# Expert loop: the down-weight remainder work moves to another engine, with the tensor engine's order reworked around it

A Trainium2 kernel in raw Bass, reviewed for correctness before it was run.

## The reference

~~~python
import jax, jax.numpy as jnp
from jax import lax
import numpy as np
D_MODEL = 1024
BATCH = 1
SEQ = 2048
DEPTH = 1
CHUNK = 64
D_MIX = D_MODEL
ATTN_WIDTH = D_MIX // 2
HEAD_DIM = 64
N_HEADS = ATTN_WIDTH // HEAD_DIM
N_KV_HEADS = 2
GQA_GROUP = N_HEADS // N_KV_HEADS
WINDOW = 128
WINDOW_CHUNKS = WINDOW // CHUNK
ROPE_THETA = 500000.0
ROPE_DIM = HEAD_DIM // 4
POOL_WIDTH = D_MIX - ATTN_WIDTH
POOL_WINDOWS = (2, 4, 8, 16)
POOL_GROUP = POOL_WIDTH // len(POOL_WINDOWS)
KV_WIDTH = N_KV_HEADS * HEAD_DIM
IN_COLS = ATTN_WIDTH + 2 * KV_WIDTH + POOL_WIDTH
N_EXPERTS = 128
EXPERT_DIM = 256
TOP_K = 8
N_EXPERT_GROUPS = 8
TOPK_GROUPS = 4
ROUTED_SCALE = 2.5
SHARED_DIM = EXPERT_DIM
EXPERT_BLOCK = 128
EPS = 1e-6
N_MOD = 6
kernel_name = "hybrid_swa_sink_pool_moe_adaln_block"
def rmsnorm(x, g):
    xf = x.astype(jnp.float32)
    y = xf * lax.rsqrt(jnp.mean(xf * xf, axis=-1, keepdims=True) + EPS)
    return (y * g.astype(jnp.float32)).astype(x.dtype)
def modulate(h, shift, scale):
    return h * (1 + scale[:, None, :]) + shift[:, None, :]
def partial_rope(t, pos):
    half = ROPE_DIM // 2
    inv = jnp.power(ROPE_THETA, -jnp.arange(half, dtype=jnp.float32) * 2.0 / ROPE_DIM)
    ang = pos.astype(jnp.float32)[..., None] * inv
    cos = jnp.cos(ang)[:, :, None, :]
    sin = jnp.sin(ang)[:, :, None, :]
    t1, t2, rest = t[..., :half], t[..., half:ROPE_DIM], t[..., ROPE_DIM:]
    return jnp.concatenate([t1 * cos - t2 * sin, t2 * cos + t1 * sin, rest], axis=-1)
def sink_window_attention(q, k, v, sinks):
    B, S = q.shape[0], q.shape[1]
    NC = S // CHUNK
    qb = q.reshape(B, NC, CHUNK, N_KV_HEADS, GQA_GROUP, HEAD_DIM)
    def band(t):
        t = t.reshape(B, NC, CHUNK, N_KV_HEADS, HEAD_DIM)
        tp = jnp.pad(t, ((0, 0), (WINDOW_CHUNKS - 1, 0), (0, 0), (0, 0), (0, 0)))
        return jnp.concatenate([tp[:, j:j + NC] for j in range(WINDOW_CHUNKS)], axis=2)
    kb, vb = band(k), band(v)
    s = jnp.einsum('bnqkgd,bnskd->bnkgqs', qb, kb) * (HEAD_DIM ** -0.5)
    key_chunk = (jnp.arange(NC)[:, None] - (WINDOW_CHUNKS - 1)
                 + (jnp.arange(WINDOW_CHUNKS * CHUNK) // CHUNK)[None, :])
    valid = key_chunk >= 0
    s = jnp.where(valid[None, :, None, None, None, :], s, -jnp.inf)
    sink = sinks.astype(jnp.float32).reshape(N_KV_HEADS, GQA_GROUP)[None, None, :, :, None, None]
    m = jnp.maximum(s.max(axis=-1, keepdims=True), sink)
    p = jnp.exp(s - m)
    denom = p.sum(axis=-1, keepdims=True) + jnp.exp(sink - m)
    o = jnp.einsum('bnkgqs,bnskd->bnqkgd', p / denom, vb)
    return o.reshape(B, S, N_HEADS * HEAD_DIM)
def multiscale_pool(u, pool_w, pool_scale):
    uf = u.astype(jnp.float32)
    B, S, _ = uf.shape
    csum0 = jnp.pad(jnp.cumsum(uf, axis=1), ((0, 0), (1, 0), (0, 0)))
    t = jnp.arange(S)
    outs = []
    for gi, w in enumerate(POOL_WINDOWS):
        lo, hi = gi * POOL_GROUP, (gi + 1) * POOL_GROUP
        upper = csum0[:, 1:, lo:hi]
        lower = csum0[:, jnp.maximum(t + 1 - w, 0), lo:hi]
        cnt = jnp.minimum(t + 1, w).astype(jnp.float32)[None, :, None]
        outs.append((upper - lower) / cnt - uf[:, :, lo:hi])
    mixed = jnp.stack(outs, axis=2)
    y = jnp.einsum('bsgc,gcd->bsgd', mixed, pool_w.astype(jnp.float32)).reshape(B, S, POOL_WIDTH)
    return (y * pool_scale.astype(jnp.float32)).astype(u.dtype)
def swiglu(h, wg, wu, wd):
    return (jax.nn.silu(h @ wg) * (h @ wu)) @ wd
def moe_ffn(h, w_router, router_bias, w_gate_e, w_up_e, w_down_e, w_sh_gate, w_sh_up, w_sh_down):
    B, S, D = h.shape
    T = B * S
    hf = h.reshape(T, D)
    scores = jax.nn.sigmoid(hf.astype(jnp.float32) @ w_router.astype(jnp.float32))
    choice = scores + router_bias.astype(jnp.float32)[None, :]
    grp = choice.reshape(T, N_EXPERT_GROUPS, N_EXPERTS // N_EXPERT_GROUPS)
    grp_score = lax.top_k(grp, 2)[0].sum(axis=-1)
    _, gidx = lax.top_k(grp_score, TOPK_GROUPS)
    gmask = jax.nn.one_hot(gidx, N_EXPERT_GROUPS, dtype=jnp.float32).sum(axis=1) > 0
    emask = jnp.repeat(gmask, N_EXPERTS // N_EXPERT_GROUPS, axis=1)
    _, eidx = lax.top_k(jnp.where(emask, choice, -jnp.inf), TOP_K)
    wts = jnp.take_along_axis(scores, eidx, axis=1)
    wts = wts / wts.sum(axis=-1, keepdims=True) * ROUTED_SCALE
    TK = T * TOP_K
    R = TK + N_EXPERTS * EXPERT_BLOCK
    NB = R // EXPERT_BLOCK
    flat_e = eidx.reshape(TK)
    flat_tok = jnp.repeat(jnp.arange(T, dtype=jnp.int32), TOP_K)
    flat_w = wts.reshape(TK)
    order = jnp.argsort(flat_e, stable=True)
    se, stok, sw = flat_e[order], flat_tok[order], flat_w[order]
    counts = jnp.bincount(flat_e, length=N_EXPERTS)
    starts = jnp.cumsum(counts) - counts
    padded = (counts + EXPERT_BLOCK - 1) // EXPERT_BLOCK * EXPERT_BLOCK
    pends = jnp.cumsum(padded)
    pstarts = pends - padded
    dest = pstarts[se] + (jnp.arange(TK) - starts[se])
    row_tok = jnp.full((R,), T, dtype=jnp.int32).at[dest].set(stok)
    row_w = jnp.zeros((R,), jnp.float32).at[dest].set(sw)
    block_e = jnp.clip(jnp.searchsorted(pends, jnp.arange(NB) * EXPERT_BLOCK, side='right'),
                       0, N_EXPERTS - 1)
    hp = jnp.concatenate([hf, jnp.zeros((1, D), hf.dtype)], axis=0)
    def expert_block(args):
        tok, rw, e = args
        xs = hp[tok]
        y = swiglu(xs, w_gate_e[e], w_up_e[e], w_down_e[e])
        return (y.astype(jnp.float32) * rw[:, None]).astype(hf.dtype)
    y = lax.map(expert_block, (row_tok.reshape(NB, EXPERT_BLOCK),
                               row_w.reshape(NB, EXPERT_BLOCK), block_e))
    routed = jnp.zeros((T + 1, D), hf.dtype).at[row_tok].add(y.reshape(R, D))[:T]
    shared = swiglu(hf, w_sh_gate, w_sh_up, w_sh_down)
    return (routed + shared).reshape(B, S, D)
def hybrid_layer(x, c, positions, ada_w, ada_b, norm1_g, w_in, attn_sinks, pool_w, pool_scale,
                 w_out, norm2_g, w_router, router_bias, w_gate_e, w_up_e, w_down_e,
                 w_sh_gate, w_sh_up, w_sh_down):
    B, S, D = x.shape
    mod = jax.nn.silu(c) @ ada_w + ada_b
    shift1, scale1, gate1, shift2, scale2, gate2 = jnp.split(mod, N_MOD, axis=-1)
    h = modulate(rmsnorm(x, norm1_g), shift1, scale1)
    proj = h @ w_in
    q = proj[..., :ATTN_WIDTH]
    k = proj[..., ATTN_WIDTH:ATTN_WIDTH + KV_WIDTH]
    v = proj[..., ATTN_WIDTH + KV_WIDTH:ATTN_WIDTH + 2 * KV_WIDTH]
    u = proj[..., ATTN_WIDTH + 2 * KV_WIDTH:]
    q = partial_rope(q.reshape(B, S, N_HEADS, HEAD_DIM).astype(jnp.float32), positions)
    k = partial_rope(k.reshape(B, S, N_KV_HEADS, HEAD_DIM).astype(jnp.float32), positions)
    v = v.reshape(B, S, N_KV_HEADS, HEAD_DIM).astype(jnp.float32)
    a = sink_window_attention(q, k, v, attn_sinks).astype(x.dtype)
    p = multiscale_pool(u, pool_w, pool_scale)
    mix = jnp.concatenate([a, p], axis=-1) @ w_out
    x = x + gate1[:, None, :] * mix
    h2 = modulate(rmsnorm(x, norm2_g), shift2, scale2)
    f = moe_ffn(h2, w_router, router_bias, w_gate_e, w_up_e, w_down_e, w_sh_gate, w_sh_up, w_sh_down)
    return x + gate2[:, None, :] * f
def setup_inputs(seed: int = 0) -> dict:
    key = jax.random.key(seed)
    ks = jax.random.split(key, 24)
    nrm = lambda k, shape, s: jax.random.normal(k, shape, jnp.float32) * s
    L, D, E, F = DEPTH, D_MODEL, N_EXPERTS, EXPERT_DIM
    x = nrm(ks[0], (BATCH, SEQ, D), 1.0)
    c = nrm(ks[1], (BATCH, D), 1.0)
    offs = jax.random.randint(ks[2], (BATCH, 1), 0, 4096, dtype=jnp.int32)
    positions = (offs + jnp.arange(SEQ, dtype=jnp.int32)[None, :]).astype(jnp.int32)
    return {
        "x": x,
        "c": c,
        "positions": positions,
        "ada_w": nrm(ks[3], (L, D, N_MOD * D), 0.5 * D ** -0.5),
        "ada_b": nrm(ks[4], (L, N_MOD * D), 0.02),
        "norm1_g": 1.0 + nrm(ks[5], (L, D), 0.02),
        "w_in": nrm(ks[6], (L, D, IN_COLS), D ** -0.5),
        "attn_sinks": nrm(ks[7], (L, N_HEADS), 0.5),
        "pool_w": nrm(ks[8], (L, len(POOL_WINDOWS), POOL_GROUP, POOL_GROUP), POOL_GROUP ** -0.5),
        "pool_scale": 1.0 + nrm(ks[9], (L, POOL_WIDTH), 0.1),
        "w_out": nrm(ks[10], (L, D_MIX, D), D_MIX ** -0.5),
        "norm2_g": 1.0 + nrm(ks[11], (L, D), 0.02),
        "w_router": nrm(ks[12], (L, D, E), D ** -0.5),
        "router_bias": nrm(ks[13], (L, E), 0.01),
        "w_gate_e": nrm(ks[14], (L, E, D, F), D ** -0.5),
        "w_up_e": nrm(ks[15], (L, E, D, F), D ** -0.5),
        "w_down_e": nrm(ks[16], (L, E, F, D), F ** -0.5),
        "w_sh_gate": nrm(ks[17], (L, D, SHARED_DIM), D ** -0.5),
        "w_sh_up": nrm(ks[18], (L, D, SHARED_DIM), D ** -0.5),
        "w_sh_down": nrm(ks[19], (L, SHARED_DIM, D), SHARED_DIM ** -0.5),
        "final_g": 1.0 + nrm(ks[20], (D,), 0.02),
    }
def reference(x, c, positions, ada_w, ada_b, norm1_g, w_in, attn_sinks, pool_w, pool_scale,
              w_out, norm2_g, w_router, router_bias, w_gate_e, w_up_e, w_down_e,
              w_sh_gate, w_sh_up, w_sh_down, final_g):
    for l in range(DEPTH):
        x = hybrid_layer(x, c, positions, ada_w[l], ada_b[l], norm1_g[l], w_in[l], attn_sinks[l],
                         pool_w[l], pool_scale[l], w_out[l], norm2_g[l], w_router[l],
                         router_bias[l], w_gate_e[l], w_up_e[l], w_down_e[l],
                         w_sh_gate[l], w_sh_up[l], w_sh_down[l])
    return rmsnorm(x, final_g)
_drawn_inputs = setup_inputs
def setup_inputs(seed=0):
    import zlib
    import numpy as np
    out = dict(_drawn_inputs(seed))
    spreads = {}
    factors = {'norm1_g': 3.485, 'attn_sinks': 200.0, 'final_g': 26.835}
    for name, (base, spread) in spreads.items():
        noise = np.random.default_rng([zlib.crc32(name.encode()), seed]).standard_normal(out[name].shape)
        drawn = base * np.exp(spread * noise) if base else spread * noise
        out[name] = __import__('jax').numpy.asarray(drawn.astype(out[name].dtype))
    for name, factor in factors.items():
        out[name] = (out[name] * factor).astype(out[name].dtype)
    return out
~~~

## The kernel before

This version passed the check below.

Parts that the change does not touch are left out, as marked.

~~~python
import concourse.bass as bass
from concourse import mybir
from contextlib import ExitStack
import numpy as np
P = 128
T = 2048
D = 1024
KD = D // P
NT = T // P
HD = 64
NH = 8
QW = NH * HD
KVW = 2 * HD
PW = 512
NPG = 4
POOL_WINDOWS = (2, 4, 8, 16)
IN = QW + 2 * KVW + PW
ROT = 16
E = 128
F = 256
TOPK = 8
NG = 8
GE = E // NG
TOPG = 4
ROUTED_SCALE = 2.5
EPS = 1e-6
PAD = T
EW = 6144
SLOTS = 2
UNROLL = 8
AHEAD = 4
ACT_PER_TILE = 7
DVE_PER_TILE = 43
TAB = 3 * P
NTABS = 10
GUW = 4096
PIECE = 1024
NEG = -1e30
COLS = dict(ident=P, band0=NPG * P, band=NPG * P, bandp=NPG * P, tri=P, cum=P, iota=P, base=P,
            blk=3, after=3, start=3, shrec=2 * NT, k128=16, inv=ROT, iotag=NG, tok=NT)
AT = {}
# ... lines 42 to 45 left out
NCONST = _n
# ... lines 47 to 92 left out
def build(nc, A, out):
    f32, i32, u32, bf16 = mybir.dt.float32, mybir.dt.int32, mybir.dt.uint32, mybir.dt.bfloat16
    ALU, ACT, AX = mybir.AluOpType, mybir.ActivationFunctionType, mybir.AxisListType
    ctx = ExitStack()
    ctx.enter_context(nc.allow_non_contiguous_dma(reason="a few small vectors, columns of 4 bytes"))
    with ctx:
        def sb(name, shape, dt=f32):
            return ctx.enter_context(nc.sbuf_tensor(name, shape, dt))
        def sem(name):
            return ctx.enter_context(nc.semaphore(name))
        h2_tab = nc.dram_tensor("h2_tab", [T + P, D], f32).ap()
        acc_tab = nc.dram_tensor("acc_tab", [T + P, D], f32).ap()
        rec_tab = nc.dram_tensor("rec_tab", [(E + 1) * T, 2], i32).ap()
        row_tab = nc.dram_tensor("row_tab", [NTABS * P], i32).ap()
# ... lines 107 to 114 left out
        W = arena[:, 0:25600]
# ... lines 116 to 127 left out
        S = arena[:, 25600:42880]
        cut = [0]
        def take(*shape):
            n = int(np.prod(shape))
            a = S[:, cut[0]:cut[0] + n]
            cut[0] += n
# ... lines 134 to 152 left out
        PT = take(NH, P)
# ... lines 154 to 169 left out
        NSTRIP = 3
# ... lines 171 to 176 left out
        smallc = sb("smallc", [P, 256])
        col = lambda n, w=1: smallc[:, n:n + w]
        ssq1, v1, l1, y1, t1, r1 = (col(n) for n in range(6))
        ssq2, v2, l2, y2, t2, r2 = (col(n) for n in range(6, 12))
        smax, sden, sexp, sinv = (col(16 + 8 * n, 8) for n in range(4))
        m8g = col(48, 64)
        gs, gm8, gif, gm, gneg, m8, eif, s8 = (col(112 + 8 * n, 8) for n in range(8))
        wsum, winv = col(176), col(177)
        posf = col(184, 8)
        gsel = small[:, 0:NG * TOPG].rearrange("p (a b) -> p a b", a=NG)
        gi = sb("gi", [P, 8], u32)
        ei = sb("ei", [P, 8], u32)
        posi = sb("posi", [P, 8], i32)
        recs = sb("recs", [P, TOPK, 2])
        toki = sb("toki", [P, NT], i32)
        pos_i = sb("pos_i", [P, NT], i32)
        offi = sb("offi", [P, NTABS], i32)
        tab = cst[0:1, AT["band0"][0]:AT["band0"][0] + (NTABS + 1) * P].bitcast(i32)
        nblk_i = sb("nblk_i", [1, 2], i32)
        rec = sb("rec", [P, UNROLL, 2], i32)
        recf = rec[:, :, :].bitcast(f32)
        PB = ctx.enter_context(nc.psum_tensor("PB", [P, 8, 512], f32))
        B = [PB[:, n, :] for n in range(8)]
        names = """c_wt c_cst c_pos c_ada0 c_ada1 c_ada2 c_win c_small c_vec c_rest settled z_pool z_fill z_rec z_dve
            p_mod p_xT p_sc p_rk p_proj p_bd p_h2T p_PT p_rt p_pv p_py p_qkT p_wo
            a_c a_trig a_xT a_exp a_qk a_u a_h2T a_PT a_rt a_v a_aT a_qkT a_sq1 a_y1 a_sq2 a_y2 a_ch
            v_c v_cb v_mod v_trig v_wo v_x1 v_sub v_v1 v_v2 v_h2 v_P v_rank v_recs v_rope v_mx v_PT v_yT v_mask v_xn v_ch v_c16
            s_xin s_xres st_x1 st_h2 st_rec
            e_cnt e_nb e_cum e_off e_tab e_row e_thr
            w_gu w_dn a_hig a_hid v_spg v_spd rec_ld xg_r0 xg_r1 xg_r2 xg_r3 xg_used gu_done eg_done h_ready hT_tr hT_a hT_sb xgT_a xgT_v y_done y_v added
            f_in0 f_in1 f_in2 f_in3 f_in4 f_sq f_v f_ln f_y f_out f_st f_g f_go f_ch""".split()
        s = {n: sem(n) for n in names}
        def W8(eng, name, val):
            if isinstance(val, int) and val <= 0:
                return
            eng.wait_ge(s[name], val)
        def settle(eng):
            eng.sem_inc(s["settled"], 1)
        def ok(j):
            return not isinstance(j, int) or 0 <= j < NT
        def tiles(eng, step, chain=None, per_tile=0):
            for i in range(-2, 2):
                step(i)
            if chain:
                n0 = chain.n
            with eng.Fori(2, 14) as i:
                if chain:
                    chain.base, chain.n = eng.snap(i * per_tile + (n0 - 2 * per_tile)), 0
                step(i)
                if chain:
                    assert chain.n == per_tile, ("per tile", chain.n)
            if chain:
                chain.base, chain.n = 0, n0 + 12 * per_tile
            for i in range(14, 18):
                step(i)
        def rows(table, i):
            return table[bass.ds(i * P, P), :]
        def over(name, width, at, dt=f32):
            return nc.alloc_sbuf_tensor_at(name, [P, width], dt, offset=arena_at + 4 * at)
        RAW = over("RAW", SLOTS * EW, 0)
        WS = over("WS", 2 * SLOTS * EW, SLOTS * EW, f32r)
        WSf = WS[:, :].bitcast(f32)
        xg = [arena[:, 36864 + n * D:36864 + (n + 1) * D] for n in range(AHEAD)]
        XR = over("XR", 2 * D, 40960, f32r)
# ... lines 241 to 243 left out
        HR = over("HR", 512, 45056, f32r)
        hh, hl = (HR[:, n * F:(n + 1) * F].rearrange("p (k n) -> p k n", k=2) for n in range(2))
        hhf = HR[:, 0:F].bitcast(f32).rearrange("p (k n) -> p k n", k=2)
        hb = arena[:, 45568:45824]
        eg = arena[:, 45824:46080]
        FG = arena[:, 46080:47104]
# ... lines 250 to 255 left out
        def _(sp):
# ... lines 257 to 294 left out
            def step(i):
                if ok(i + 2) and not (isinstance(i, int) and i == -2):
                    W8(sp, "v_xn", i + 2)
                    sp.dma_start(xin, rows(A["x"][0], i + 2)).then_inc(s["s_xin"], 16)
# ... lines 299 to 308 left out
            def load(m, slot, part):
                at = slot * EW
                if isinstance(m, int) and m == 0:
                    src = lambda name: A[{"gate": "w_sh_gate", "up": "w_sh_up", "down": "w_sh_down"}[name]][0].rearrange("(k p) n -> p k n", p=P)
                else:
                    e = sp.value_load(tab[0:1, bass.ds(m + (9 * P - 1), 1)] if not isinstance(m, int) else tab[0:1, 9 * P + m - 1:9 * P + m],
                                      min_val=0, max_val=E - 1)
                    src = lambda name: A[f"w_{name}_e"][0, bass.ds(e, 1)].rearrange("a (k p) n -> p (a k) n", p=P)
                if part == "gu":
                    guv = RAW[:, at:at + GUW].rearrange("p (k a n) -> p k a n", k=KD, a=2)
                    sp.dma_start(guv[:, :, 0, :], src("gate")).then_inc(s["w_gu"], 16)
                    sp.dma_start(guv[:, :, 1, :], src("up")).then_inc(s["w_gu"], 16)
                else:
                    sp.dma_start(RAW[:, at + GUW:at + EW].rearrange("p (k n) -> p k n", k=2),
                                 src("down")).then_inc(s["w_dn"], 16)
            sp.wait_ge(s["p_proj"], NT)
            load(0, 0, "gu")
            load(0, 0, "dn")
            sp.wait_ge(s["e_off"], 1)
            sp.dma_start(row_tab.rearrange("(a p) -> p a", p=P), offi[:, :]).then_inc(s["e_row"], 16)
            sp.wait_ge(s["e_row"], 16)
            sp.dma_start(tab[:, 0:NTABS * P], row_tab.rearrange("(a n) -> a n", a=1)).then_inc(s["e_tab"], 16)
            sp.wait_ge(s["e_tab"], 16)
            sp.wait_ge(s["p_wo"], NT)
            nload = sp.value_load(nblk_i[0:1, 1:2], min_val=TOPK + 1, max_val=E + 1)
            sp.wait_ge(s["w_gu"], 32)
            load(1, 1, "gu")
            sp.wait_ge(s["w_dn"], 16)
            load(1, 1, "dn")
            with sp.Fori(1, E // SLOTS + 1) as q:
                for n in range(SLOTS):
                    m = sp.snap(q * SLOTS + n)
                    with sp.If(m < nload):
                        sp.wait_ge(s["w_gu"], m * 32)
                        settle(sp)
                        sp.wait_ge(s["v_spg"], m - 1)
                        settle(sp)
                        load(m, n, "gu")
                        sp.wait_ge(s["w_dn"], m * 16)
                        settle(sp)
                        sp.wait_ge(s["v_spd"], m - 1)
                        settle(sp)
                        load(m, n, "dn")
            sp.wait_ge(s["w_gu"], nload * 32)
            settle(sp)
            sp.wait_ge(s["w_dn"], nload * 16)
            settle(sp)
            sp.dma_start(FG, A["final_g"].rearrange("(a n) -> a n", a=1).to_broadcast([P, D])).then_inc(s["f_g"], 16)
            sp.wait_ge(s["f_go"], 1)
            for n, (lo, hi) in enumerate(groups):
                sp.dma_start(fa[:, lo:hi, :], acc_tab[lo * P:hi * P, :].rearrange("(t p) n -> p t n", p=P)).then_inc(s[f"f_in{n}"], 16)
            for t in range(NT):
                sp.wait_ge(s["f_out"], t + 1)
                sp.dma_start(out[t * P:(t + 1) * P, :], fa[:, t, :]).then_inc(s["f_st"], 16)
            sp.wait_ge(s["f_st"], 16 * NT)
        @block.gpsimd
        def _(g):
            v = pad_rec.rearrange("p (a b c) -> p a b c", b=P, c=2)
            g.iota(v[:, :, :, 0], pattern=[[0, T // P // 2], [1, P]], base=PAD, channel_multiplier=0).then_inc(s["z_rec"], 1)
            g.memset(v[:, :, :, 1], 0).then_inc(s["z_rec"], 1)
            g.iota(rec[:, :, 0], pattern=[[0, UNROLL]], base=PAD, channel_multiplier=1).then_inc(s["z_pool"], 1)
            g.memset(rec[:, :, 1], 0).then_inc(s["z_pool"], 1)
            g.wait_ge(s["z_dve"], 1)
            for n in range(2):
                at = T + n * (P // 2)
                g.dma_start(acc_tab[at:at + P // 2, :], zeros[0:P // 2, :]).then_inc(s["added"], 16)
            def step(i):
                if ok(i - 2):
                    W8(g, "v_recs", i - 1)
                    settle(g)
                    for j in range(TOPK):
                        g.indirect_dma_start(rec_tab, bass.IndirectOffsetOnAxis(ap=posi[:, j:j + 1], axis=0),
                                             recs[:, j, :].bitcast(i32), None).then_inc(s["st_rec"], 16)
            g.wait_ge(s["z_fill"], 48)
            tiles(g, step)
            g.wait_ge(s["st_rec"], 16 * TOPK * NT)
            g.wait_ge(s["e_tab"], 16)
            g.wait_ge(s["z_pool"], 2)
            g.wait_ge(s["e_thr"], 1)
            g.wait_ge(s["st_h2"], 16 + 16 * NT)
            g.wait_ge(s["st_x1"], 16 * NT)
            nblk = g.value_load(nblk_i[0:1, 0:1], min_val=NT + 1, max_val=NT + 255)
            def load_rec(b, slot):
                off = g.value_load(tab[0:1, bass.ds(b + 1, 1)] if not isinstance(b, int) else tab[0:1, b + 1:b + 2],
                                   min_val=0, max_val=(E + 1) * T - P)
                g.dma_start(rec[:, slot, :], rec_tab[bass.ds(off, P), :]).then_inc(s["rec_ld"], 16)
            def gather(n):
                settle(g)
                g.indirect_dma_start(xg[n % AHEAD], None, h2_tab,
                                     bass.IndirectOffsetOnAxis(ap=rec[:, n % UNROLL, 0:1], axis=0)).then_inc(s[f"xg_r{n % AHEAD}"], 16)
            for n in range(AHEAD + 2):
                load_rec(n, n)
            g.wait_ge(s["rec_ld"], 16 * (AHEAD + 2))
            for n in range(AHEAD):
                gather(n)
            with g.Fori(0, (256 + NT) // UNROLL) as q:
                with g.If(q * UNROLL < nblk + 1):
                    for n in range(UNROLL):
                        b = g.snap(q * UNROLL + n)
                        with g.If(b < nblk + 1):
                            g.wait_ge(s["xg_used"], b + 1)
                            g.wait_ge(s["rec_ld"], b * 16 + 16 * (AHEAD + 2))
                            gather(n + AHEAD)
                            g.wait_ge(s["y_v"], b + 2)
                            g.wait_ge(s["added"], b * 16 + 32)
                            settle(g)
                            g.indirect_dma_start(acc_tab, bass.IndirectOffsetOnAxis(ap=rec[:, (n - 1) % UNROLL, 0:1], axis=0),
                                                 ys[(n - 1) % 2], None, compute_op=ALU.add).then_inc(s["added"], 16)
                            load_rec(b + (AHEAD + 2), (n + AHEAD + 2) % UNROLL)
                    settle(g)
            g.wait_ge(s["added"], nblk * 16 + 48)
            g.wait_ge(s["rec_ld"], nblk * 16 + 16 * (AHEAD + 3))
            g.sem_inc(s["f_go"], 1)
        @block.scalar
        def _(act):
            ch = Chain(act, s["a_ch"])
            A_ = nc.scalar.activation
            act.wait_ge(s["c_vec"], 16)
            A_(smallc[:, 8:16], smallc[:, 0:8], ACT.Exp, scale=-1.0).then_inc(s["a_c"], 1)
            act.wait_ge(s["v_trig"], 2)
            A_(trig[:, 0], trig[:, 0], ACT.Sin)
            A_(trig[:, 1], trig[:, 1], ACT.Sin).then_inc(s["a_trig"], 1)
            def step(i):
                if ok(i + 1):
                    W8(act, "p_xT", i + 2)
                    A_(xT[:, 0:4, :], B[2].rearrange("p (a b) -> p a b", a=4), ACT.Copy)
                    A_(xT[:, 4:8, :], B[3].rearrange("p (a b) -> p a b", a=4), ACT.Copy).then_inc(s["a_xT"], 1)
                if ok(i - 1):
                    W8(act, "v_x1", i)
                    ch.link(A_(sq, x1, ACT.Square, accum_out=ssq2))
                    act.sem_inc(s["a_sq2"], 1)
                    W8(act, "v_v2", i)
                    ch.link(A_(l2, v2, ACT.Ln))
                    A_(y2, l2, ACT.Exp, scale=-0.5).then_inc(s["a_y2"], 1)
                if ok(i):
                    W8(act, "v_sub", i + 1)
                    A_(sexp, sexp, ACT.Exp)
                    A_(sc, sc, ACT.Exp).then_inc(s["a_exp"], 1)
# ... lines 447 to 491 left out
            act.wait_ge(s["e_thr"], 1)
            nblk = act.value_load(nblk_i[0:1, 0:1], min_val=NT + 1, max_val=NT + 255)
            def upper(m, pieces):
                for k in pieces:
                    if isinstance(m, int):
                        r0, w0 = (m & 1) * EW + k * PIECE, (m & 1) * (2 * EW) + k * PIECE
                        to, of = WS[:, w0:w0 + PIECE], RAW[:, r0:r0 + PIECE]
                    else:
                        r0, w0 = act.snap((m & 1) * EW + k * PIECE), act.snap((m & 1) * (2 * EW) + k * PIECE)
                        to, of = WS[:, bass.ds(w0, PIECE)], RAW[:, bass.ds(r0, PIECE)]
                    nc.scalar.copy(to, of).then_inc(s["a_hig" if k < 4 else "a_hid"], 1)
            def rows_upper():
                for n in range(2):
                    A_(xh[:, 4 * n:4 * n + 4, :], B[2 + n].rearrange("p (a b) -> p a b", a=4), ACT.Copy).then_inc(s["xgT_a"], 1)
            act.wait_ge(s["w_gu"], 32)
            upper(0, range(4))
            act.wait_ge(s["xg_used"], 1)
            rows_upper()
            act.wait_ge(s["w_dn"], 16)
            upper(0, range(4, 6))
            act.wait_ge(s["w_gu"], 64)
            upper(1, range(4))
            with act.Fori(0, (256 + NT) // UNROLL) as q:
                with act.If(q * UNROLL < nblk + 1):
                    for n in range(UNROLL):
                        b = act.snap(q * UNROLL + n)
                        with act.If(b < nblk + 1):
                            md = act.value_load(tab[0:1, bass.ds(b + (6 * P + 1), 1)], min_val=0, max_val=E)
                            mg = act.value_load(tab[0:1, bass.ds(b + (6 * P + 2), 1)], min_val=0, max_val=E)
                            act.wait_ge(s["gu_done"], b + 2)
                            A_(eg, B[7][:, 0:F], ACT.Silu).then_inc(s["eg_done"], 1)
                            act.wait_ge(s["xg_used"], b + 2)
                            rows_upper()
                            with act.If(mg > 0):
                                act.wait_ge(s["w_gu"], mg * 32 + 32)
                                settle(act)
                                upper(mg, range(4))
                            act.wait_ge(s["hT_tr"], b + 1)
                            A_(hh, B[6][:, 0:F].rearrange("p (a b) -> p a b", a=2), ACT.Copy).then_inc(s["hT_a"], 1)
                            with act.If(md > 0):
                                act.wait_ge(s["w_dn"], md * 16 + 16)
                                settle(act)
                                upper(md, range(4, 6))
                            settle(act)
                    settle(act)
            for n, (lo, hi) in enumerate(groups):
                act.wait_ge(s[f"f_in{n}"], 16)
                for t in range(lo, hi):
                    A_(fsq[:, t, :], fa[:, t, :], ACT.Square, accum_out=fss[:, t:t + 1]).then_inc(s["f_sq"], 1)
                act.wait_ge(s["f_v"], n + 1)
                A_(fl[:, lo:hi], fv[:, lo:hi], ACT.Ln).then_inc(s["f_ln"], 1)
                act.wait_ge(s["f_ln"], n + 1)
                A_(fy[:, lo:hi], fl[:, lo:hi], ACT.Exp, scale=-0.5).then_inc(s["f_y"], 1)
        @block.vector
        def _(v):
            ch = Chain(v, s["v_ch"])
            V = nc.vector
# ... lines 549 to 562 left out
            MAGIC = 12582912.0
# ... lines 564 to 573 left out
            LIM = 3.1415925
# ... lines 575 to 592 left out
            v.wait_ge(s["st_h2"], 16)
            v.wait_ge(s["added"], 32)
            V.memset(uP, 0.0)
            V.memset(vE, 0.0)
# ... lines 597 to 599 left out
            def rstd(ssq, vv, y, t, r, ready, got, n):
                W8(v, ready[0], n)
                V.tensor_scalar(vv, ssq, 1.0 / D, EPS, ALU.mult, ALU.add).then_inc(s[ready[1]], 1)
                W8(v, got, n if ready[0] != "f_y" else n + 1)
                W8(v, ready[1], n)
                link(V.tensor_tensor(t, y, y, ALU.mult))
# ... lines 606 to 608 left out
            def step(i):
# ... lines 610 to 615 left out
                if ok(i):
                    W8(v, "p_sc", i + 1)
                    V.tensor_scalar(sc[:, 0:4, :], B[0].rearrange("p (a b) -> p a b", a=4), HD ** -0.5, None, ALU.mult)
                    link(V.tensor_scalar(sc[:, 4:8, :], B[1].rearrange("p (a b) -> p a b", a=4), HD ** -0.5, None, ALU.mult))
                    if isinstance(i, int) and i == 0:
                        link(V.memset(sc[0:HD, :, HD:P], NEG))
                    link(V.tensor_reduce(smax, sc, AX.X, ALU.max))
                    link(V.tensor_tensor(smax, smax, sinkb[:, :], ALU.max))
                    V.tensor_tensor(sexp, sinkb[:, :], smax, ALU.subtract)
                    V.tensor_tensor(sc, sc, smax.unsqueeze(2).to_broadcast([P, NH, P]), ALU.subtract).then_inc(s["v_sub"], 1)
                if ok(i - 1):
                    rstd(ssq2, v2, y2, t2, r2, ("a_sq2", "v_v2"), "a_y2", i)
# ... lines 628 to 638 left out
                if ok(i - 2):
# ... lines 640 to 646 left out
                    V.tensor_copy(recs[:, :, 1], s8)
                    tk = toki[:, bass.ds(i - 2, 1)] if not isinstance(i, int) else toki[:, i - 2:i - 1]
                    V.tensor_copy(recs[:, :, 0].bitcast(i32), tk.to_broadcast([P, TOPK])).then_inc(s["v_recs"], 1)
                if ok(i + 1):
                    W8(v, "a_qk", i + 2)
                    W8(v, "a_trig", 1)
                    cosv = trig[:, 0, bass.ds(i + 1, 1), :] if not isinstance(i, int) else trig[:, 0, i + 1:i + 2, :]
                    sinv_ = trig[:, 1, bass.ds(i + 1, 1), :] if not isinstance(i, int) else trig[:, 1, i + 1:i + 2, :]
                    V.tensor_tensor(ropeA, qk[:, :, 0:ROT], cosv.to_broadcast([P, NH + 2, ROT]), ALU.mult)
                    V.tensor_tensor(ropeB[:, :, 0:8], qk[:, :, 8:16], sinv_[:, :, 0:8].to_broadcast([P, NH + 2, 8]), ALU.mult)
# ... lines 657 to 669 left out
                if ok(i - 1):
# ... lines 671 to 674 left out
                    link(V.tensor_tensor(choice, scores, rbias[:, :], ALU.add))
                    settle(v)
                    for g_ in range(NG):
                        last = V.max(m8g[:, 8 * g_:8 * g_ + 8], choice[:, GE * g_:GE * (g_ + 1)])
                    link(last)
                    m3 = m8g.rearrange("p (g n) -> p g n", g=NG)
                    link(V.tensor_tensor(gs, m3[:, :, 0], m3[:, :, 1], ALU.add))
                    settle(v)
                    link(V.max(gm8, gs))
                    settle(v)
                    link(V.max_index(gi[:, :], gm8, gs))
                    link(V.tensor_copy(gif, gi[:, :]))
# ... lines 687 to 692 left out
                    link(V.tensor_tensor(cv, cv, gneg.unsqueeze(2).to_broadcast([P, NG, GE]), ALU.add))
                    settle(v)
                    link(V.max(m8, choice))
                    settle(v)
                    V.max_index(ei[:, :], m8, choice)
                    settle(v)
                    link(V.match_replace(repl, m8, choice, -3e38))
                    W8(v, "p_rk", i - 1)
# ... lines 701 to 715 left out
            tiles(v, step, ch, DVE_PER_TILE)
            link(V.tensor_tensor(rk, base, C("base"), ALU.subtract))
            v.sem_inc(s["e_cnt"], 1)
            v.wait_ge(s["e_nb"], 1)
# ... lines 720 to 743 left out
            link(V.tensor_tensor(gm8[:, 0:3], gm8[:, 0:3], C("start"), ALU.max))
            link(V.tensor_tensor(gm[:, 0:3], C("blk"), gm8[:, 0:3], ALU.subtract))
            V.tensor_scalar(s8[:, 0:3], gm[:, 0:3], 0.0, None, ALU.is_equal)
            link(V.tensor_scalar(gneg[:, 0:3], gm[:, 0:3], float(P), None, ALU.mult))
            link(V.scalar_tensor_tensor(out=gneg[:, 0:3], in0=gs[:, 0:3], scalar=float(T), in1=gneg[:, 0:3], op0=ALU.mult, op1=ALU.add))
            V.tensor_scalar(offi[:, 0:3], gneg[:, 0:3], float((E + 1) * T - P), None, ALU.min)
            link(V.tensor_scalar(eif[:, 0:3], m8[:, 0:3], 1.0, None, ALU.add))
            link(V.tensor_tensor(posf[:, 0:3], eif[:, 0:3], nl.to_broadcast([P, 3]), ALU.is_lt))
            link(V.tensor_tensor(posf[:, 0:3], posf[:, 0:3], s8[:, 0:3], ALU.mult))
            V.tensor_tensor(offi[:, 6:9], posf[:, 0:3], eif[:, 0:3], ALU.mult)
            V.tensor_tensor(offi[:, 3:6], m8[:, 0:3], cumn[:, E - 1:E].to_broadcast([P, 3]), ALU.min)
            link(V.tensor_tensor(repl, cumn, C("tok")[:, 0:1].to_broadcast([P, E]), ALU.is_le))
            link(V.tensor_reduce(gs[:, 4:5], repl, AX.X, ALU.add))
            V.tensor_copy(offi[:, 9:10], gs[:, 4:5]).then_inc(s["e_off"], 1)
            V.memset(HR[:, :].bitcast(f32), 0.0).then_inc(s["hT_sb"], 1)
            v.wait_ge(s["hT_sb"], 1)
            v.sem_inc(s["y_v"], 1)
            v.sem_inc(s["e_thr"], 1)
            v.wait_ge(s["e_tab"], 16)
            nblk = v.value_load(nblk_i[0:1, 0:1], min_val=NT + 1, max_val=NT + 255)
            def lower(m, pieces, done=None):
                for k in pieces:
                    if isinstance(m, int):
                        r0, w0 = (m & 1) * EW + k * PIECE, (m & 1) * (2 * EW) + k * PIECE
                        hi, lo, raw = WSf[:, w0:w0 + PIECE], WS[:, w0 + EW:w0 + EW + PIECE], RAW[:, r0:r0 + PIECE]
                    else:
                        r0, w0 = v.snap((m & 1) * EW + k * PIECE), v.snap((m & 1) * (2 * EW) + k * PIECE)
                        hi, lo, raw = WSf[:, bass.ds(w0, PIECE)], WS[:, bass.ds(w0 + EW, PIECE)], RAW[:, bass.ds(r0, PIECE)]
                    if k < 4:
                        v.wait_ge(s["a_hig"], m * 4 + (k + 1))
                    else:
                        v.wait_ge(s["a_hid"], m * 2 + (k - 3))
                    last = V.tensor_tensor(lo, raw, hi, ALU.subtract)
                if done:
                    last.then_inc(s[done], 1)
            def rows_lower(count):
                for n in range(2):
                    v.wait_ge(s["xgT_a"], count * 2 + (n + 1))
                    V.tensor_tensor(xl[:, 4 * n:4 * n + 4, :], B[2 + n].rearrange("p (a b) -> p a b", a=4),
                                    xhf[:, 4 * n:4 * n + 4, :], ALU.subtract).then_inc(s["xgT_v"], 1)
            lower(0, range(4), "v_spg")
            rows_lower(0)
            lower(0, range(4, 6), "v_spd")
            lower(1, range(4), "v_spg")
            with v.Fori(0, (256 + NT) // UNROLL) as q:
                with v.If(q * UNROLL < nblk + 1):
                    for n in range(UNROLL):
                        b = v.snap(q * UNROLL + n)
                        with v.If(b < nblk + 1):
                            md = v.value_load(tab[0:1, bass.ds(b + (6 * P + 1), 1)], min_val=0, max_val=E)
                            mg = v.value_load(tab[0:1, bass.ds(b + (6 * P + 2), 1)], min_val=0, max_val=E)
                            v.wait_ge(s["eg_done"], b + 1)
                            V.tensor_tensor(hb, eg, B[7][:, F:2 * F], ALU.mult).then_inc(s["h_ready"], 1)
                            v.wait_ge(s["xg_used"], b + 2)
                            rows_lower(b + 1)
                            with v.If(mg > 0):
                                lower(mg, range(4), "v_spg")
                            v.wait_ge(s["y_done"], b + 1)
                            v.wait_ge(s["added"], b * 16 + 16)
                            for c in range(2):
                                last = V.scalar_tensor_tensor(out=ys[(n - 1) % 2][:, c * 512:(c + 1) * 512], in0=B[4 + c], scalar=recf[:, (n - 1) % UNROLL, 1:2],
                                                              in1=G2[:, c * 512:(c + 1) * 512], op0=ALU.mult, op1=ALU.mult)
                            last.then_inc(s["y_v"], 1)
                            v.wait_ge(s["hT_a"], b + 1)
                            V.tensor_tensor(hl, B[6][:, 0:F].rearrange("p (a b) -> p a b", a=2), hhf, ALU.subtract).then_inc(s["hT_sb"], 1)
                            with v.If(md > 0):
                                lower(md, range(4, 6), "v_spd")
                            settle(v)
                    settle(v)
            v.wait_ge(s["f_g"], 16)
            fch = Chain(v, s["f_ch"])
            for n, (lo, hi) in enumerate(groups):
                vv, yy, tt, rr = (a[:, lo:hi] for a in (fv, fy, ft, fr))
                v.wait_ge(s["f_sq"], hi)
                V.tensor_scalar(vv, fss[:, lo:hi], 1.0 / D, EPS, ALU.mult, ALU.add).then_inc(s["f_v"], 1)
                v.wait_ge(s["f_y"], n + 1)
                v.wait_ge(s["f_v"], n + 1)
                fch.link(V.tensor_tensor(tt, yy, yy, ALU.mult))
                fch.link(V.tensor_tensor(tt, tt, vv, ALU.mult))
                fch.link(V.tensor_scalar(tt, tt, -0.5, 1.5, ALU.mult, ALU.add))
                fch.link(V.tensor_tensor(rr, tt, yy, ALU.mult))
                for t in range(lo, hi):
                    V.scalar_tensor_tensor(out=fa[:, t, :], in0=fa[:, t, :], scalar=fr[:, t:t + 1], in1=FG, op0=ALU.mult, op1=ALU.mult).then_inc(s["f_out"], 1)
        @block.tensor
        def _(pe):
            mm, tr = nc.tensor.matmul, nc.tensor.transpose
            pe.wait_ge(s["v_cb"], 1)
            for m in range(12):
                pe.wait_ge(s[f"c_ada{m % NSTRIP}"], 32 * (m // NSTRIP + 1))
                W8(pe, "v_mod", m - 1)
                for k in range(KD):
                    last = mm(B[m % 2], cb[:, k, :], ada[m % NSTRIP][:, k, :], start=(k == 0), stop=(k == KD - 1))
                last.then_inc(s["p_mod"], 1)
            def transposes(banks, src, name):
                for k in range(KD):
                    last = tr(B[banks[k // 4]][:, (k % 4) * P:(k % 4 + 1) * P], src[:, k * P:(k + 1) * P], ident)
                last.then_inc(s[name], 1)
            def step(i):
# ... lines 842 to 844 left out
                if ok(i):
                    W8(pe, "a_qkT", i + 1)
                    settle(pe)
                    for h in range(NH):
                        g_, j = h // 4, h % 4
# ... lines 850 to 869 left out
                if ok(i):
                    W8(pe, "a_u", i + 1)
                    bd = C("band0") if isinstance(i, int) and i == 0 else C("band")
                    for g_ in range(NPG):
                        cs = slice(g_ * P, (g_ + 1) * P)
# ... lines 875 to 894 left out
                if ok(i):
# ... lines 896 to 900 left out
                    O = B[0].rearrange("p (a b) -> p a b", a=4)
# ... lines 902 to 925 left out
                        for k in range(KD):
                            last = mm(B[4 + n], mixT[:, k, :], w_out[:, k, n * 512:(n + 1) * 512], start=(k == 0), stop=(k == KD - 1))
                    last.then_inc(s["p_wo"], 1)
            pe.wait_ge(s["v_wo"], 1)
            pe.wait_ge(s["c_win"], 16)
            tiles(pe, step)
            pe.wait_ge(s["e_cnt"], 1)
            tr(B[6][:, 0:P], rk, ident).then_inc(s["e_nb"], 1)
            pe.wait_ge(s["e_cnt"], 2)
            mm(B[6][:, P:2 * P], scores, C("cum"), start=True, stop=True)
            mm(B[6][:, 2 * P:3 * P], sg[:, 0:E], C("cum"), start=True, stop=True).then_inc(s["e_nb"], 1)
            pe.wait_ge(s["e_tab"], 16)
            pe.wait_ge(s["e_thr"], 1)
            nblk = pe.value_load(nblk_i[0:1, 0:1], min_val=NT + 1, max_val=NT + 255)
            pe.sem_inc(s["gu_done"], 1)
            pe.wait_ge(s["xg_r0"], 16)
            transposes((2, 3), xg[0], "xg_used")
            def parts(bank, hi, lo, w, K):
                for k in range(K):
                    mm(bank, hi[:, k, :], w(k, 0), start=(k == 0), stop=False)
                    mm(bank, hi[:, k, :], w(k, EW), start=False, stop=False)
                    last = mm(bank, lo[:, k, :], w(k, 0), start=False, stop=(k == K - 1))
                return last
            with pe.Fori(0, (256 + NT) // UNROLL) as q:
                with pe.If(q * UNROLL < nblk + 1):
                    for n in range(UNROLL):
                        b = pe.snap(q * UNROLL + n)
                        with pe.If(b < nblk + 1):
                            l0 = pe.value_load(tab[0:1, bass.ds(b + 3 * P, 1)], min_val=0, max_val=E)
                            l1 = pe.value_load(tab[0:1, bass.ds(b + (3 * P + 1), 1)], min_val=0, max_val=E)
                            at = pe.snap((l1 & 1) * (2 * EW))
                            pe.wait_ge(s["v_spg"], l1 + 1)
                            pe.wait_ge(s["xgT_a"], b * 2 + 2)
                            pe.wait_ge(s["xgT_v"], b * 2 + 2)
                            parts(B[7], xh, xl, lambda k, o: WS[:, bass.ds(at + (o + k * 512), 512)], KD).then_inc(s["gu_done"], 1)
                            m = n + 1
                            pe.wait_ge(s[f"xg_r{m % AHEAD}"], (q * (UNROLL // AHEAD) + (m // AHEAD + 1)) * 16)
                            transposes((2, 3), xg[m % AHEAD], "xg_used")
                            pe.wait_ge(s["y_v"], b + 1)
                            pe.wait_ge(s["hT_sb"], b + 1)
                            pe.wait_ge(s["v_spd"], l0 + 1)
                            at0 = pe.snap((l0 & 1) * (2 * EW))
                            for c in range(2):
                                last = parts(B[4 + c], hh, hl, lambda k, o: WS[:, bass.ds(at0 + (o + GUW + k * D + c * 512), 512)], 2)
                            last.then_inc(s["y_done"], 1)
                            pe.wait_ge(s["h_ready"], b + 1)
                            for k in range(2):
                                last = tr(B[6][:, k * P:(k + 1) * P], hb[:, k * P:(k + 1) * P], ident)
                            last.then_inc(s["hT_tr"], 1)
                    settle(pe)
_INS = ["x", "c", "positions", "ada_w", "ada_b", "norm1_g", "w_in", "attn_sinks", "pool_w", "pool_scale", "w_out",
        "norm2_g", "w_router", "router_bias", "w_gate_e", "w_up_e", "w_down_e", "w_sh_gate", "w_sh_up", "w_sh_down",
        "final_g"]
def kernel(**inputs):
    import concourse.bacc as _bacc
    from concourse.bass_utils import run_bass_kernel_spmd as _run
    nc = _bacc.Bacc("TRN2", target_bir_lowering=False, num_devices=1)
    arrays, aps = {}, {}
    for name in _INS:
        arrays[f"in_{name}"] = np.ascontiguousarray(inputs[name])
    arrays["in_consts"] = constants()
    for name in _INS + ["consts"]:
        a = arrays[f"in_{name}"]
        aps[name] = nc.dram_tensor(f"in_{name}", a.shape, mybir.dt.from_np(a.dtype), kind="ExternalInput").ap()
    o = nc.dram_tensor("out_0", (T, D), mybir.dt.float32, kind="ExternalOutput").ap()
    build(nc, aps, o)
    r = _run(nc, [arrays], core_ids=[0])
    return r.results[0]["out_0"].reshape(1, T, D)
~~~

## The change

The vector engine is crowded in the expert loop, so the low-order parts of the down weights (`raw - hi` for pieces 4 and 5) are now computed on GpSimd, with `g_spd` replacing `v_spd` for the loads and the matmuls. On the tensor engine, the transposes of `hb` are placed between the two 512-column halves of the down projection. ScalarE can then start on the transposed hidden rows while the second half still runs. The `l0` load is also moved closer to its use.

~~~diff
--- before.py
+++ after.py
@@ -202,9 +202,9 @@
             a_c a_trig a_xT a_exp a_qk a_u a_h2T a_PT a_rt a_v a_aT a_qkT a_sq1 a_y1 a_sq2 a_y2 a_ch
             v_c v_cb v_mod v_trig v_wo v_x1 v_sub v_v1 v_v2 v_h2 v_P v_rank v_recs v_rope v_mx v_PT v_yT v_mask v_xn v_ch v_c16
             s_xin s_xres st_x1 st_h2 st_rec
             e_cnt e_nb e_cum e_off e_tab e_row e_thr
-            w_gu w_dn a_hig a_hid v_spg v_spd rec_ld xg_r0 xg_r1 xg_r2 xg_r3 xg_used gu_done eg_done h_ready hT_tr hT_a hT_sb xgT_a xgT_v y_done y_v added
+            w_gu w_dn a_hig a_hid v_spg g_spd rec_ld xg_r0 xg_r1 xg_r2 xg_r3 xg_used gu_done eg_done h_ready hT_tr hT_a hT_sb xgT_a xgT_v y_done y_v added
             f_in0 f_in1 f_in2 f_in3 f_in4 f_sq f_v f_ln f_y f_out f_st f_g f_go f_ch""".split()
         s = {n: sem(n) for n in names}
         def W8(eng, name, val):
             if isinstance(val, int) and val <= 0:
@@ -345,9 +345,9 @@
                         settle(sp)
                         load(m, n, "gu")
                         sp.wait_ge(s["w_dn"], m * 16)
                         settle(sp)
-                        sp.wait_ge(s["v_spd"], m - 1)
+                        sp.wait_ge(s["g_spd"], m - 1)
                         settle(sp)
                         load(m, n, "dn")
             sp.wait_ge(s["w_gu"], nload * 32)
             settle(sp)
@@ -400,8 +400,21 @@
                 load_rec(n, n)
             g.wait_ge(s["rec_ld"], 16 * (AHEAD + 2))
             for n in range(AHEAD):
                 gather(n)
+            def lower(m):
+                for k in (4, 5):
+                    if isinstance(m, int):
+                        r0, w0 = (m & 1) * EW + k * PIECE, (m & 1) * (2 * EW) + k * PIECE
+                        hi, lo, raw = WSf[:, w0:w0 + PIECE], WS[:, w0 + EW:w0 + EW + PIECE], RAW[:, r0:r0 + PIECE]
+                    else:
+                        r0, w0 = g.snap((m & 1) * EW + k * PIECE), g.snap((m & 1) * (2 * EW) + k * PIECE)
+                        hi, lo, raw = WSf[:, bass.ds(w0, PIECE)], WS[:, bass.ds(w0 + EW, PIECE)], RAW[:, bass.ds(r0, PIECE)]
+                    g.wait_ge(s["a_hid"], m * 2 + (k - 3))
+                    settle(g)
+                    last = g.tensor_tensor(lo, raw, hi, ALU.subtract)
+                last.then_inc(s["g_spd"], 1)
+            lower(0)
             with g.Fori(0, (256 + NT) // UNROLL) as q:
                 with g.If(q * UNROLL < nblk + 1):
                     for n in range(UNROLL):
                         b = g.snap(q * UNROLL + n)
@@ -414,8 +427,12 @@
                             settle(g)
                             g.indirect_dma_start(acc_tab, bass.IndirectOffsetOnAxis(ap=rec[:, (n - 1) % UNROLL, 0:1], axis=0),
                                                  ys[(n - 1) % 2], None, compute_op=ALU.add).then_inc(s["added"], 16)
                             load_rec(b + (AHEAD + 2), (n + AHEAD + 2) % UNROLL)
+                            md = g.value_load(tab[0:1, bass.ds(b + (6 * P + 1), 1)], min_val=0, max_val=E)
+                            with g.If(md > 0):
+                                lower(md)
+                            settle(g)
                     settle(g)
             g.wait_ge(s["added"], nblk * 16 + 48)
             g.wait_ge(s["rec_ld"], nblk * 16 + 16 * (AHEAD + 3))
             g.sem_inc(s["f_go"], 1)
@@ -768,12 +785,9 @@
                         hi, lo, raw = WSf[:, w0:w0 + PIECE], WS[:, w0 + EW:w0 + EW + PIECE], RAW[:, r0:r0 + PIECE]
                     else:
                         r0, w0 = v.snap((m & 1) * EW + k * PIECE), v.snap((m & 1) * (2 * EW) + k * PIECE)
                         hi, lo, raw = WSf[:, bass.ds(w0, PIECE)], WS[:, bass.ds(w0 + EW, PIECE)], RAW[:, bass.ds(r0, PIECE)]
-                    if k < 4:
-                        v.wait_ge(s["a_hig"], m * 4 + (k + 1))
-                    else:
-                        v.wait_ge(s["a_hid"], m * 2 + (k - 3))
+                    v.wait_ge(s["a_hig"], m * 4 + (k + 1))
                     last = V.tensor_tensor(lo, raw, hi, ALU.subtract)
                 if done:
                     last.then_inc(s[done], 1)
             def rows_lower(count):
@@ -782,16 +796,14 @@
                     V.tensor_tensor(xl[:, 4 * n:4 * n + 4, :], B[2 + n].rearrange("p (a b) -> p a b", a=4),
                                     xhf[:, 4 * n:4 * n + 4, :], ALU.subtract).then_inc(s["xgT_v"], 1)
             lower(0, range(4), "v_spg")
             rows_lower(0)
-            lower(0, range(4, 6), "v_spd")
             lower(1, range(4), "v_spg")
             with v.Fori(0, (256 + NT) // UNROLL) as q:
                 with v.If(q * UNROLL < nblk + 1):
                     for n in range(UNROLL):
                         b = v.snap(q * UNROLL + n)
                         with v.If(b < nblk + 1):
-                            md = v.value_load(tab[0:1, bass.ds(b + (6 * P + 1), 1)], min_val=0, max_val=E)
                             mg = v.value_load(tab[0:1, bass.ds(b + (6 * P + 2), 1)], min_val=0, max_val=E)
                             v.wait_ge(s["eg_done"], b + 1)
                             V.tensor_tensor(hb, eg, B[7][:, F:2 * F], ALU.mult).then_inc(s["h_ready"], 1)
                             v.wait_ge(s["xg_used"], b + 2)
@@ -805,10 +817,8 @@
                                                               in1=G2[:, c * 512:(c + 1) * 512], op0=ALU.mult, op1=ALU.mult)
                             last.then_inc(s["y_v"], 1)
                             v.wait_ge(s["hT_a"], b + 1)
                             V.tensor_tensor(hl, B[6][:, 0:F].rearrange("p (a b) -> p a b", a=2), hhf, ALU.subtract).then_inc(s["hT_sb"], 1)
-                            with v.If(md > 0):
-                                lower(md, range(4, 6), "v_spd")
                             settle(v)
                     settle(v)
             v.wait_ge(s["f_g"], 16)
             fch = Chain(v, s["f_ch"])
@@ -950,9 +960,8 @@
                 with pe.If(q * UNROLL < nblk + 1):
                     for n in range(UNROLL):
                         b = pe.snap(q * UNROLL + n)
                         with pe.If(b < nblk + 1):
-                            l0 = pe.value_load(tab[0:1, bass.ds(b + 3 * P, 1)], min_val=0, max_val=E)
                             l1 = pe.value_load(tab[0:1, bass.ds(b + (3 * P + 1), 1)], min_val=0, max_val=E)
                             at = pe.snap((l1 & 1) * (2 * EW))
                             pe.wait_ge(s["v_spg"], l1 + 1)
                             pe.wait_ge(s["xgT_a"], b * 2 + 2)
@@ -960,19 +969,20 @@
                             parts(B[7], xh, xl, lambda k, o: WS[:, bass.ds(at + (o + k * 512), 512)], KD).then_inc(s["gu_done"], 1)
                             m = n + 1
                             pe.wait_ge(s[f"xg_r{m % AHEAD}"], (q * (UNROLL // AHEAD) + (m // AHEAD + 1)) * 16)
                             transposes((2, 3), xg[m % AHEAD], "xg_used")
+                            l0 = pe.value_load(tab[0:1, bass.ds(b + 3 * P, 1)], min_val=0, max_val=E)
                             pe.wait_ge(s["y_v"], b + 1)
                             pe.wait_ge(s["hT_sb"], b + 1)
-                            pe.wait_ge(s["v_spd"], l0 + 1)
+                            pe.wait_ge(s["g_spd"], l0 + 1)
                             at0 = pe.snap((l0 & 1) * (2 * EW))
-                            for c in range(2):
-                                last = parts(B[4 + c], hh, hl, lambda k, o: WS[:, bass.ds(at0 + (o + GUW + k * D + c * 512), 512)], 2)
-                            last.then_inc(s["y_done"], 1)
+                            down_w = lambda c: lambda k, o: WS[:, bass.ds(at0 + (o + GUW + k * D + c * 512), 512)]
+                            parts(B[4], hh, hl, down_w(0), 2)
                             pe.wait_ge(s["h_ready"], b + 1)
                             for k in range(2):
                                 last = tr(B[6][:, k * P:(k + 1) * P], hb[:, k * P:(k + 1) * P], ident)
                             last.then_inc(s["hT_tr"], 1)
+                            parts(B[5], hh, hl, down_w(1), 2).then_inc(s["y_done"], 1)
                     settle(pe)
 _INS = ["x", "c", "positions", "ada_w", "ada_b", "norm1_g", "w_in", "attn_sinks", "pool_w", "pool_scale", "w_out",
         "norm2_g", "w_router", "router_bias", "w_gate_e", "w_up_e", "w_down_e", "w_sh_gate", "w_sh_up", "w_sh_down",
         "final_g"]
~~~

## The check

The check is the build for the chip, then a run in the instruction-level simulator with its race detector on. The run must end, and the outputs must be finite and agree with the reference within bounds. The ways it can end:

A. it passes
B. a data race: two accesses to the same memory (SBUF, PSUM or DRAM) that nothing orders, a PSUM bank conflict among them
C. a semaphore race: a wait that different increments can meet, or an increment or clear that is not ordered with a wait and can change what the wait sees
D. deadlock or hang: instructions wait on each other for ever, whether the build finds the cycle, the simulator stops, or the run times out
E. NaN or inf turns up in an output or on the way
F. wrong values: finite, but they differ from the reference by more than the check allows
G. a read of memory that was never written or still holds another tile's data, or an access out of bounds
H. the build refuses the kernel: no space, an operand or instruction that the hardware rules do not allow, or a check of the builder such as low-precision accumulation
I. the chip stops the program with an error

## The review, before the run

Trip `b` of the expert loop runs gate/up for row block `b` and the down projection for block `b-1`.

**Least trusted: `hh` across the new tensor-engine order.** PE now runs `parts(B[4], hh, hl, down_w(0), 2)`, then the `hb` transposes with `hT_tr`, then `parts(B[5], hh, hl, down_w(1), 2)` with `y_done`.
- ScalarE in the same trip does `act.wait_ge(s["hT_tr"], b + 1)` and then `A_(hh, B[6]...)`, which overwrites `hh`.
- Before the change, `hT_tr` came after both halves, so its increment proved that every read of `hh` was over. Now six matmuls come after it. Four read `hh` as an operand: `hi` times both weight parts, for k = 0 and 1.
- Other ScalarE waits in the trip before that write are `gu_done` b+2, `xg_used` b+2 and sometimes `w_gu`. All are met by work that precedes the down projection. ScalarE never waits on `y_done`.
- The write of `hh` is therefore unordered with the reads for `B[5]`, from b = 0 onward.
- The overlap is real in time. By the Trainium skill's TensorE page, an isolated warm N=512 matmul gap is about 216 ns, so six take over 1 µs, longer than a short ACTIVATE needs to begin writing.

**Second place, same cause: the upper down weights.** After `hT_tr`, ScalarE may run `upper(md, range(4, 6))`.
- The `md` entry is set only when block `b` is the first of its expert `l1`; when it is set, `md = l1 + 1`.
- If block `b-1` belonged to `l0 = l1 - 1`, `md & 1` equals `l0 & 1`. The copy then overwrites the `WS` slot that the `B[5]` matmuls are still reading.
- `w_dn` orders only the load of `RAW`.

**`hl`: safe.** VectorE waits `y_done` b+1 before the `ys` work, and writes `hl` after it.

**`WS` lower parts on GpSimd: safe.** `lower(md)` follows `g.wait_ge(s["y_v"], b + 2)`. VectorE gives that increment after its `y_done` b+1 wait, so both halves of trip `b` are finished. PE reads the result after `g_spd >= l0 + 1`. Pieces 4 and 5 each wait for their own `a_hid` count, `m*2+1` and `m*2+2`.

**`RAW` reuse: safe.** SP waits `g_spd >= m-1` before reloading a slot, so `lower(m-2)` is done. The second subtract carries the increment and the first precedes it on the same engine; each Q7 core takes its share in order.

**Prologue: no deadlock.** `lower(0)` needs `a_hid` 1 and 2. These need `xg_used` 1, hence `xg_r0`, and all `AHEAD` gathers are issued before `lower(0)`.

**Loop: no deadlock.** GpSimd's `lower(m)` in trip `b` needs PE and VectorE only through trip `b`. The first use as `l0 = m` is in trip b+2 or later. VectorE's `added` wait in trip b+2 needs the scatter from trip `b`, which is issued before `lower`. PE's `h_ready` b+1 is raised before VectorE waits `y_done`, so the new PE order closes no cycle.

**Counts: safe.** `g_spd` rises once for expert 0 and once per nonzero `md`, exactly as `v_spd` did. Every visible `v_spd` use is replaced.

**PSUM: safe.** The transposes write `B[6]`. The next trip's transposes wait for the next `hT_sb`, given after VectorE reads `B[6]`. `B[4]` and `B[5]` are read after `y_done` and rewritten after `y_v`.

**Build and access rules: no trouble seen.** GpSimd touches SBUF only. Operand widths match the former VectorE code, and float32r output from GpSimd carries only a small risk.

**Numerics.** The subtraction itself is unchanged. If the overlap went unreported, columns 512 to 1023 would mix two blocks' hidden rows and the values would be wrong. With the race detector on, the unordered accesses should be reported first.

A 3%, B 88%, C 1%, D 1%, E 1%, F 3%, G 1%, H 2%, I 0%.

Forecast: B.

## The result

The version failed with a data race.

~~~text
RaceCondition: Single-core race (core 0)
WRITE(HR_52) without proper synchronization with prior op READ(HR_52) which is PE instruction #1925, but this WRITE is only synchronized with PE instructions through #1923.
Prior Instruction I-6691 :  PE Matmult out=[dt.float32@PB_set+2560:[[4096, 128], [1, 512]]] in=[dt.float32r@WS_50_set:R[PE_tmp_6689][[24576, 128], [1, 512]], dt.float32r@HR_52_set:[[512, 128], [1, 128]]] start_tensor_calc=False stop_tensor_calc=False tile_size=(128, 128) tile_position=(0, 0) 
Current Instruction I-2095 : ACT Activation wait:S[hT_tr]>=R[Activation_tmp_2091] out=[dt.float32r@HR_52_set:[[512, 128], [1, 256]]] in=[dt.float32@PB_set+3072:[[4096, 128], [1, 256]], 0, 1, 0] func=ActivationFunctionType.Copy  update:S[hT_a]++1
~~~

## The repair

A later version passed the same check. Against the failing version:

~~~diff
--- before.py
+++ after.py
@@ -197,19 +197,19 @@
         recf = rec[:, :, :].bitcast(f32)
         PB = ctx.enter_context(nc.psum_tensor("PB", [P, 8, 512], f32))
         B = [PB[:, n, :] for n in range(8)]
         names = """c_wt c_cst c_pos c_ada0 c_ada1 c_ada2 c_win c_small c_vec c_rest settled z_pool z_fill z_rec z_dve
             p_mod p_xT p_sc p_rk p_proj p_bd p_h2T p_PT p_rt p_pv p_py p_qkT p_wo
             a_c a_trig a_xT a_exp a_qk a_u a_h2T a_PT a_rt a_v a_aT a_qkT a_sq1 a_y1 a_sq2 a_y2 a_ch
             v_c v_cb v_mod v_trig v_wo v_x1 v_sub v_v1 v_v2 v_h2 v_P v_rank v_recs v_rope v_mx v_PT v_yT v_mask v_xn v_ch v_c16
             s_xin s_xres st_x1 st_h2 st_rec
             e_cnt e_nb e_cum e_off e_tab e_row e_thr
-            w_gu w_dn a_hig a_hid v_spg g_spd rec_ld xg_r0 xg_r1 xg_r2 xg_r3 xg_used gu_done eg_done h_ready hT_tr hT_a hT_sb xgT_a xgT_v y_done y_v added
+            w_gu w_dn a_hig a_hid v_spg g_spd rec_ld xg_r0 xg_r1 xg_r2 xg_r3 xg_used gu_done eg_done h_ready hT_a hT_sb xgT_a xgT_v y_done y_v added
             f_in0 f_in1 f_in2 f_in3 f_in4 f_sq f_v f_ln f_y f_out f_st f_g f_go f_ch""".split()
         s = {n: sem(n) for n in names}
         def W8(eng, name, val):
             if isinstance(val, int) and val <= 0:
                 return
             eng.wait_ge(s[name], val)
         def settle(eng):
             eng.sem_inc(s["settled"], 1)
         def ok(j):
@@ -537,19 +537,19 @@
                             mg = act.value_load(tab[0:1, bass.ds(b + (6 * P + 2), 1)], min_val=0, max_val=E)
                             act.wait_ge(s["gu_done"], b + 2)
                             A_(eg, B[7][:, 0:F], ACT.Silu).then_inc(s["eg_done"], 1)
                             act.wait_ge(s["xg_used"], b + 2)
                             rows_upper()
                             with act.If(mg > 0):
                                 act.wait_ge(s["w_gu"], mg * 32 + 32)
                                 settle(act)
                                 upper(mg, range(4))
-                            act.wait_ge(s["hT_tr"], b + 1)
+                            act.wait_ge(s["y_done"], b + 1)
                             A_(hh, B[6][:, 0:F].rearrange("p (a b) -> p a b", a=2), ACT.Copy).then_inc(s["hT_a"], 1)
                             with act.If(md > 0):
                                 act.wait_ge(s["w_dn"], md * 16 + 16)
                                 settle(act)
                                 upper(md, range(4, 6))
                             settle(act)
                     settle(act)
             for n, (lo, hi) in enumerate(groups):
                 act.wait_ge(s[f"f_in{n}"], 16)
@@ -973,20 +973,19 @@
                             l0 = pe.value_load(tab[0:1, bass.ds(b + 3 * P, 1)], min_val=0, max_val=E)
                             pe.wait_ge(s["y_v"], b + 1)
                             pe.wait_ge(s["hT_sb"], b + 1)
                             pe.wait_ge(s["g_spd"], l0 + 1)
                             at0 = pe.snap((l0 & 1) * (2 * EW))
                             down_w = lambda c: lambda k, o: WS[:, bass.ds(at0 + (o + GUW + k * D + c * 512), 512)]
                             parts(B[4], hh, hl, down_w(0), 2)
                             pe.wait_ge(s["h_ready"], b + 1)
                             for k in range(2):
-                                last = tr(B[6][:, k * P:(k + 1) * P], hb[:, k * P:(k + 1) * P], ident)
-                            last.then_inc(s["hT_tr"], 1)
+                                tr(B[6][:, k * P:(k + 1) * P], hb[:, k * P:(k + 1) * P], ident)
                             parts(B[5], hh, hl, down_w(1), 2).then_inc(s["y_done"], 1)
                     settle(pe)
 _INS = ["x", "c", "positions", "ada_w", "ada_b", "norm1_g", "w_in", "attn_sinks", "pool_w", "pool_scale", "w_out",
         "norm2_g", "w_router", "router_bias", "w_gate_e", "w_up_e", "w_down_e", "w_sh_gate", "w_sh_up", "w_sh_down",
         "final_g"]
 def kernel(**inputs):
     import concourse.bacc as _bacc
     from concourse.bass_utils import run_bass_kernel_spmd as _run
     nc = _bacc.Bacc("TRN2", target_bir_lowering=False, num_devices=1)
~~~

## Which parts matter

Each of these was run through the same check:

- only the part of the repair at lines 546 to 546 (from `act.wait_ge(s["hT_tr"], b + 1)`) of the failing version: passed the check
- only the part of the repair at lines 982 to 983 (from `last = tr(B[6][:, k * P:(k + 1) * P], hb[:, k * P:(k + 1) * P], ident)`) of the failing version: deadlocked ("DeadlockException: Deadlock detected! / simulate(): machine quiescent with 7 timeline(s) still parked — deadlock: /   core 0 I-2095: parked on SemWait { wait: SyncWait { sync_type: semaphore, id: 193, ant_name: Some("hT_tr"), wait_mode: sem_ge_reg, wait_value: None, wait_reg: Some("Activation_tmp_2091") }, receive_overhead_ns: 8 }")

## Why

The fault lies in the new order on the tensor engine, combined with a ScalarE wait that stayed as it was. In the failing version a trip `b` ends on PE in this order:

- `parts(B[4], hh, hl, down_w(0), 2)`
- `pe.wait_ge(s["h_ready"], b + 1)`, then two transposes of `hb` into `B[6]`, then `last.then_inc(s["hT_tr"], 1)`
- `parts(B[5], hh, hl, down_w(1), 2).then_inc(s["y_done"], 1)`

ScalarE in the same trip runs `act.wait_ge(s["hT_tr"], b + 1)` and then copies `B[6]` into `hh`. `hh` is also an operand of four of the six `B[5]` matmuls that follow the increment.

In the version before the change, both halves and their `y_done` came first and the transposes came last. There `hT_tr` meant two things: `B[6]` is filled, and every read of `hh` in this trip is over. After the reorder it means the first, and of the second only that the `B[4]` reads are over.

The message fits this step by step. The write is an Activation that waits on `hT_tr`, reads `PB_set+3072` (6 × 512, so `B[6]`) and writes 256 columns of HR, which is `hh`. The prior read is a matmul into `PB_set+2560` (5 × 512, so `B[5]`), with HR columns 0 to 127 as one input, which is `hh` with k = 0.

Its start and stop flags are both False. Of the two matmuls in `parts` that read `hh` with k = 0, the first has start True, so this is the second, the one with `w(k, EW)`. If each matmul takes one number, the last transpose is #1923, the first `B[5]` matmul #1924 and the named one #1925. That agrees with "only synchronized with PE instructions through #1923".

The cure is one line: `act.wait_ge(s["y_done"], b + 1)` in place of the `hT_tr` wait. Run alone, it passed. `y_done` rises once per trip, on the last `B[5]` matmul, so b+1 means the down projection of trip `b` is finished. The transposes precede that matmul on PE. The Trainium skill's TensorE page says matmuls complete in program order, so the same count also covers the filling of `B[6]`.

This orders the accesses; it does not just quiet the checker. By the code, it also orders `upper(md, range(4, 6))`, which comes later on ScalarE in the same trip. That copy can rewrite the `WS` slot the `B[5]` matmuls read, when `md` and `l0` have the same parity. The run reported only HR, so it does not show this second overlap.

The other repair lines cure nothing. Dropping the increment on the transposes, run alone, deadlocked: ScalarE still waits on `hT_tr`, which nothing raises any more. Together with the new wait, that removal and the deletion of the name `hT_tr` are only clean-up. The move of the subtraction to GpSimd, `g_spd` and the later `l0` load stay unchanged in the version that passed, so they are not the fault.

The cost is that ScalarE now waits for the second half, so its part of the intended overlap is gone. Putting the transposes back after both halves, with the `hT_tr` wait kept, should also restore the order; not run. The evidence does not settle what values would have come out, or how either version compares in time.

## On a chip

Yes, probably: the engines synchronise only through semaphores and the skill's architecture page calls unsynchronised access to one memory a real hazard, so ScalarE could replace `hh` while the `B[5]` matmuls still read it and columns 512 to 1023 of a block would mix two blocks' hidden rows. This rests on that page and the code; no chip run is shown, and on trips where ScalarE reaches the wait late the damage might not appear.

## The review in hindsight

The review was right on the letter, the buffer and both sides of the race. The deciding step was to ask what `hT_tr` had proved before the move: "Before the change, `hT_tr` came after both halves, so its increment proved that every read of `hh` was over." It then listed ScalarE's other waits and found that "ScalarE never waits on `y_done`", which is exactly the wait that the repair adds.

It also checked the neighbouring buffers by the same test. It cleared `hl` because VectorE waits on `y_done` first, and it named the upper down weights in `WS` as a second overlap. The run does not confirm that second one, since only HR was reported, but the same repaired line orders it.

One weak point: the estimate that the overlap lasts "over 1 µs" uses 216 ns per matmul, a gap for isolated matmuls. In a stream of weight loads and matmuls the gap can be shorter, about 131 ns at N=512, which would make six take under 1 µs; these operands are also float32r. The forecast did not need it, because the missing order already follows from the waits.

## What to carry to other kernels

When an instruction that raises a semaphore is moved earlier on its engine, list everything that the increment used to prove, not only the data it is named after. No access that now follows the increment is covered by it any more, so look at each waiter and at all it writes afterwards, later instructions on that engine included. Here a wait on the semaphore of the last `B[5]` matmul, which follows every read of `hh` in the trip, restored the order. Elsewhere, check that the increment proves the last reader complete (as one on that reader or on a later compute instruction of that engine does), that its count belongs to the same trip, that the earlier accesses are complete when it rises, and that the new wait closes no cycle. Removing an increment while a wait still depends on it can end in deadlock, as it did here, so change the wait first.
